# A change to a kernel

A Trainium2 kernel in Tile for eight cores. Each change is traced through the code before it is run; then its result is given, and at the end why.

## The inputs

From the reference program:

~~~python
D_MODEL = 1024
BATCH = 1
SEQ = 256
DEPTH = 2
N_A_LAYERS = max(1, DEPTH // 2)
N_B_LAYERS = DEPTH - N_A_LAYERS
D_RNN = D_MODEL
N_RG_BLOCKS = 8
RG_BW = D_RNN // N_RG_BLOCKS
CONV_WIDTH = 4
RG_C = 8.0
N_HEADS = 8
HEAD_DIM = 128
D_ATTN = N_HEADS * HEAD_DIM
MOBA_BLOCK = 256
MOBA_TOPK = 3
Q_CHUNK = 64
ROPE_THETA = 10000.0
EPS = 1e-6
NEG_INF = -1e30
kernel_name = "hawk_moba_yoco_hybrid"
_drawn_inputs = setup_float32
def setup_float32(seed: int = 0) -> dict:
    key = jax.random.key(0)
    ks = jax.random.split(key, 24)
    f32 = jnp.float32
    nA, nB = N_A_LAYERS, N_B_LAYERS
    def nrm(k, shape, scale):
        return jax.random.normal(k, shape, f32) * scale
    x = jax.random.normal(ks[0], (BATCH, SEQ, D_MODEL), f32)
    a_norm = 1.0 + nrm(ks[1], (nA, D_MODEL), 0.02)
    a_in_w = nrm(ks[2], (nA, D_MODEL, 2 * D_RNN), D_MODEL ** -0.5)
    a_conv_w = nrm(ks[3], (nA, CONV_WIDTH, D_RNN), CONV_WIDTH ** -0.5)
    a_conv_b = nrm(ks[4], (nA, D_RNN), 0.02)
    a_r_w = nrm(ks[5], (nA, N_RG_BLOCKS, RG_BW, RG_BW), RG_BW ** -0.5)
    a_r_b = nrm(ks[6], (nA, D_RNN), 0.02)
    a_i_w = nrm(ks[7], (nA, N_RG_BLOCKS, RG_BW, RG_BW), RG_BW ** -0.5)
    a_i_b = nrm(ks[8], (nA, D_RNN), 0.02)
    a_c = jax.random.uniform(ks[9], (nA, D_RNN), f32, 0.9, 0.999)
    a_base = a_c ** (1.0 / RG_C)
    a_lambda = jnp.log(a_base) - jnp.log1p(-a_base)
    a_out_w = nrm(ks[10], (nA, D_RNN, D_MODEL), D_RNN ** -0.5)
    kv_norm = 1.0 + nrm(ks[11], (D_MODEL,), 0.02)
    kv_w = nrm(ks[12], (D_MODEL, 2 * D_ATTN), D_MODEL ** -0.5)
    k_norm = 1.0 + nrm(ks[13], (HEAD_DIM,), 0.02)
    b_norm = 1.0 + nrm(ks[14], (nB, D_MODEL), 0.02)
    b_in_w = nrm(ks[15], (nB, D_MODEL, 2 * D_ATTN), D_MODEL ** -0.5)
    q_norm = 1.0 + nrm(ks[16], (nB, HEAD_DIM), 0.02)
    b_out_w = nrm(ks[17], (nB, D_ATTN, D_MODEL), D_ATTN ** -0.5)
    return {"x": x, "a_norm": a_norm, "a_in_w": a_in_w, "a_conv_w": a_conv_w, "a_conv_b": a_conv_b,
            "a_r_w": a_r_w, "a_r_b": a_r_b, "a_i_w": a_i_w, "a_i_b": a_i_b, "a_lambda": a_lambda,
            "a_out_w": a_out_w, "kv_norm": kv_norm, "kv_w": kv_w, "k_norm": k_norm,
            "b_norm": b_norm, "b_in_w": b_in_w, "q_norm": q_norm, "b_out_w": b_out_w}
def setup_float32(seed=0):
    import zlib
    import numpy as np
    out = dict(_drawn_inputs(seed))
    spreads = {}
    factors = {'a_norm': 6.02,
     'a_r_b': 8.0,
     'a_i_b': 8.0,
     'kv_norm': 8.0,
     'k_norm': 8.0,
     'b_norm': 8.0,
     'q_norm': 8.0}
    for name, (base, spread) in spreads.items():
        noise = np.random.default_rng([zlib.crc32(name.encode()), seed]).standard_normal(out[name].shape)
        drawn = base * np.exp(spread * noise) if base else spread * noise
        out[name] = __import__('jax').numpy.asarray(drawn.astype(out[name].dtype))
    for name, factor in factors.items():
        out[name] = (out[name] * factor).astype(out[name].dtype)
    return out
def setup_inputs():
    return {k: jnp.asarray(v).astype(jnp.bfloat16) for k, v in setup_float32(0).items()}
~~~

## The kernel

This version passes the check below. Lines that stand in the diff are not repeated here, as marked.

~~~python
import math
import numpy as np
import concourse.bass as bass
from concourse import mybir
BF = mybir.dt.bfloat16
HF = mybir.dt.float16
F32 = mybir.dt.float32
AF = mybir.ActivationFunctionType
ALU = mybir.AluOpType
P = 128
EPS = 1e-6
NEG = -1e30
RG_C = 8.0
SYNC = mybir.DependencyInfo(mybir.DependencyClass.Sync, mybir.DependencyReason.DATA)
def input_shard_spec():
    c = ("core_a", "core_b", "hbm")
    return {
        "a_conv_w": (None, None, c),
        "a_conv_b": (None, c),
        "a_r_w": (None, c, None, None),
        "a_r_b": (None, c),
        "a_i_w": (None, c, None, None),
        "a_i_b": (None, c),
        "a_lambda": (None, c),
        "a_out_w": (None, None, c),
        "b_out_w": (None, None, c),
    }
def rope_table():
    half = 64
    inv = 10000.0 ** (-np.arange(half, dtype=np.float32) / np.float32(half))
    ang = inv[:, None].astype(np.float32) * np.arange(256, dtype=np.float32)[None, :]
    ang = np.concatenate([ang, ang], axis=0)
    return np.stack([np.cos(ang), np.sin(ang)], axis=1).astype(np.float32)
def kernel(tc, ins, outs):
# ... lines 35 to 126 stand in the diff
    x2g = [st([P, 8, P], HF, f"x2g{t}") for t in range(2)]
    og = [st([P, P], HF, f"og{t}") for t in range(2)]
    ogg = [st([P, 8, P], HF, f"ogg{t}") for t in range(2)]
# ... lines 130 to 135 stand in the diff
        def gather(i, dst, src):
            inc = cc.remote_dma_broadcast_einops(
# ... lines 138 to 219 stand in the diff
        ti = st([P, 256], F32, "ti")
        tg = st([P, 2, P], F32, "tg")
# ... lines 222 to 230 stand in the diff
        V.tensor_tensor(w[:], a[:], a[:], ALU.mult)
        V.scalar_tensor_tensor(w[:], w[:], 1.0, tl[:], ALU.add, ALU.mult)
        for t in range(2):
            tt = slice(t * P, (t + 1) * P)
            S.activation(w[:, tt], w[:, tt], AF.Sqrt, scale=1.0 / 16)
        S.preload_act_table_set("natural_log_exp_and_others")
# ... lines 237 to 249 stand in the diff
            V.tensor_tensor_scan(
                hs[:, tt], a[:, tt], bt[:, tt],
                0.0 if t == 0 else hs[:, t * P - 1 : t * P], ALU.mult, ALU.add,
# ... lines 253 to 376 stand in the diff
                out[0, t * P : (t + 1) * P, :], obg[t][:].rearrange("p k n -> p (k n)")
            )
~~~

## The check

Each version is built for the chip and then run in the instruction-level simulator with its race detector on. The run must end, and the outputs must be finite and agree with the reference within bounds. A version can fail by a data race, a semaphore race, a deadlock, NaN or inf, wrong values, a read of memory that it has not written, or a refusal by the build. The simulator fills memory that was never written with NaN and refuses most reads of bytes that still belong to an earlier tile. Tile gives a tile its slot at its first write; tiles of one tag take their slots in the order in which the code first writes them, while other ready work may be reordered; a deadlock over slots is found when the kernel is built.

## Change 1, to the kernel above

~~~diff
--- before.py
+++ after.py
@@ -35,92 +35,17 @@
     nc = tc.nc
     tab_d = nc.inline_tensor(rope_table(), name="rope_tab")
     with tc.tile_pool(name="sb", bufs=1) as sb, tc.tile_pool(
-        name="ps", bufs=7, space=bass.MemoryType.PSUM
-    ) as pp, tc.tile_pool(name="psw", bufs=1, space=bass.MemoryType.PSUM) as pw:
+        name="ps", bufs=1, space=bass.MemoryType.PSUM
+    ) as pp:
         with tc.manual_schedule():
-            body(tc, nc, ins, outs[0], tab_d, sb, pp, pw)
-def body(tc, nc, ins, out, tab_d, sb, pp, pw):
-    def ps(shape, dt=F32):
-        return pp.tile(shape, dt, name="ps", tag="ps")
+            body(tc, nc, ins, outs[0], tab_d, sb, pp)
+def body(tc, nc, ins, out, tab_d, sb, pp):
+    def ps(bank, shape, dt=F32):
+        return pp.tile(shape, dt, name="ps_" + bank, tag=bank)
     def st(shape, dt, name):
         return sb.tile(shape, dt, name=name)
     V, S, G, PE, SY = nc.vector, nc.scalar, nc.gpsimd, nc.tensor, nc.sync
     x = ins["x"]
-    xt = [st([P, 1024], BF, f"x{t}") for t in range(2)]
-    wA = st([P, 2, 8, P], BF, "wA")
-    prmA = st([8, P], BF, "prmA")
-    prmB = st([8, P], BF, "prmB")
-    prmC = st([18, P], BF, "prmC")
-    rw = st([P, 2, P], BF, "rw")
-    SY.dma_start(xt[0][:], x[0, 0:P, :])
-    S.dma_start(prmA[:], ins["a_norm"][0].rearrange("(k p) -> k p", p=P))
-    SY.dma_start(xt[1][:], x[0, P : 2 * P, :])
-    SY.dma_start(prmB[0:4], ins["a_conv_w"][0])
-    acol = S.partition_id() * P
-    wa_src = ins["a_in_w"][0].rearrange("(k p) n -> p k n", p=P)
-    S.dma_start(wA[:, 0], wa_src[:, :, bass.ds(acol, P)])
-    SY.dma_start(rw[:, 0], ins["a_r_w"][0, 0])
-    SY.dma_start(rw[:, 1], ins["a_i_w"][0, 0])
-    for row, nm in ((4, "a_lambda"), (5, "a_r_b"), (6, "a_i_b"), (7, "a_conv_b")):
-        SY.dma_start(prmB[row : row + 1], ins[nm][:, :])
-    S.dma_start(wA[:, 1], wa_src[:, :, bass.ds(acol + 1024, P)])
-    S.preload_act_table_set("softplus")
-    col = SY.partition_id() * P
-    xc = st([P, 2, P], BF, "xc")
-    SY.dma_start(prmC[0:8], ins["kv_norm"].rearrange("(k p) -> k p", p=P))
-    SY.dma_start(prmC[8:16], ins["b_norm"][0].rearrange("(k p) -> k p", p=P))
-    SY.dma_start(prmC[16:17], ins["k_norm"][:].unsqueeze(0))
-    SY.dma_start(prmC[17:18], ins["q_norm"][:, :])
-    SY.dma_start(xc[:], x[0].rearrange("(t p) d -> p t d", p=P)[:, :, bass.ds(col, P)])
-    wAo = st([P, 8, P], BF, "wAo")
-    SY.dma_start(wAo[:], ins["a_out_w"][0].rearrange("(k p) n -> p k n", p=P))
-    W4r = st([P, 4, 8, P], BF, "W4r")
-    W4 = st([P, 4, 8, P], HF, "W4")
-    kv_src = ins["kv_w"].rearrange("(k p) n -> p k n", p=P)
-    b_src = ins["b_in_w"][0].rearrange("(k p) n -> p k n", p=P)
-    tab = st([P, 2, 256], F32, "tab")
-    SY.dma_start(W4r[:, 0], kv_src[:, :, bass.ds(col, P)])
-    SY.dma_start(tab[:], tab_d[:, :, :])
-    SY.dma_start(W4r[:, 1], b_src[:, :, bass.ds(col, P)])
-    ident = st([P, P], BF, "ident")
-    mask = st([P, P], BF, "mask")
-    rot = st([P, P], BF, "rot")
-    idh = st([P, P], HF, "idh")
-    ones = st([P, P], BF, "ones")
-    onef = st([P, 1], F32, "onef")
-    epsb = st([P, 1], F32, "epsb")
-    mhalf = st([P, 2], F32, "mhalf")
-    xbn = st([P, 4 + 256], HF, "xbn")
-    wrm = st([P, 512], BF, "wrm")
-    V.memset(ones[:], 1.0)
-    V.memset(wrm[:], 0.0)
-    V.memset(onef[:], 1.0)
-    V.memset(epsb[:], EPS)
-    V.memset(mhalf[:], -0.5)
-    V.memset(xbn[:, 0:4], 0.0)
-    G.memset(ident[:], 0.0)
-    G.affine_select(
-        ident[:], ident[:], pattern=[[-1, P]], base=0, channel_multiplier=1,
-        compare_op=ALU.not_equal, fill=1.0,
-    )
-    G.memset(mask[:], 0.0)
-    G.affine_select(
-        mask[:], mask[:], pattern=[[-1, P]], base=0, channel_multiplier=1,
-        compare_op=ALU.is_ge, fill=NEG,
-    )
-    G.memset(rot[:], 0.0)
-    G.affine_select(
-        rot[:], rot[:], pattern=[[-1, P]], base=-64, channel_multiplier=1,
-        compare_op=ALU.not_equal, fill=-1.0,
-    )
-    G.affine_select(
-        rot[:], rot[:], pattern=[[-1, P]], base=64, channel_multiplier=1,
-        compare_op=ALU.not_equal, fill=1.0,
-    )
-    wps = pw.tile([P, 512], F32, name="wps")
-    def warm(n, w=512):
-        for _ in range(n):
-            PE.matmul(wps[:, 0:w], ones[:], wrm[:, 0:w], start=True, stop=True)
     y = [st([P, P], HF, f"y{t}") for t in range(2)]
     yg = [st([P, 8, P], HF, f"yg{t}") for t in range(2)]
     x2b = [st([P, P], HF, f"x2b{t}") for t in range(2)]
@@ -130,6 +55,31 @@
     ob = [st([P, P], BF, f"ob{t}") for t in range(2)]
     obg = [st([P, 8, P], BF, f"obg{t}") for t in range(2)]
     bufs = yg + x2g + ogg + obg
+    xt = [st([P, 1024], BF, f"x{t}") for t in range(2)]
+    wA = st([P, 2, 8, P], BF, "wA")
+    prmA = st([8, P], BF, "prmA")
+    prmB = st([8, P], BF, "prmB")
+    prmC = st([18, P], BF, "prmC")
+    rw = st([P, 2, P], BF, "rw")
+    xc = st([P, 2, P], BF, "xc")
+    wAo = st([P, 8, P], BF, "wAo")
+    wBo = st([P, 8, P], BF, "wBo")
+    W4r = st([P, 4, 8, P], BF, "W4r")
+    W4 = st([P, 4, 8, P], HF, "W4")
+    tab = st([P, 2, 256], F32, "tab")
+    wa_src = ins["a_in_w"][0].rearrange("(k p) n -> p k n", p=P)
+    kv_src = ins["kv_w"].rearrange("(k p) n -> p k n", p=P)
+    b_src = ins["b_in_w"][0].rearrange("(k p) n -> p k n", p=P)
+    ident = st([P, P], BF, "ident")
+    mask = st([P, P], BF, "mask")
+    rot = st([P, P], BF, "rot")
+    idh = st([P, P], HF, "idh")
+    ones = st([P, P], BF, "ones")
+    onef = st([P, 1], F32, "onef")
+    mhalf = st([P, 2], F32, "mhalf")
+    epsb = st([P, 1], F32, "epsb")
+    xbn = st([P, 4 + 256], HF, "xbn")
+    wrm = st([P, 512], BF, "wrm")
     with tc.collective(
         replica_groups=[list(range(8))], shared_outs=[b[:] for b in bufs], sems=8
     ) as cc:
@@ -138,82 +88,141 @@
                 dst[:], src[:], remote_sem=cc.sems[i], repeat="R p f -> S p R f"
             )
             cc.wait_inc(cc.sems[i], inc, acquire=[dst[:]])
-            return cc.last_trigger
+        SY.dma_start(xt[0][:], x[0, 0:P, :])
+        S.preload_act_table_set("softplus")
+        S.dma_start(prmA[:], ins["a_norm"][0].rearrange("(k p) -> k p", p=P))
+        SY.dma_start(xt[1][:], x[0, P : 2 * P, :])
+        SY.dma_start(prmB[0:4], ins["a_conv_w"][0])
+        acol = S.partition_id() * P
+        S.dma_start(wA[:, 0], wa_src[:, :, bass.ds(acol, P)])
+        SY.dma_start(rw[:, 0], ins["a_r_w"][0, 0])
+        SY.dma_start(rw[:, 1], ins["a_i_w"][0, 0])
+        S.dma_start(wA[:, 1], wa_src[:, :, bass.ds(acol + 1024, P)])
+        col = SY.partition_id() * P
+        SY.dma_start(wAo[:], ins["a_out_w"][0].rearrange("(k p) n -> p k n", p=P))
+        SY.dma_start(W4r[:, 0], kv_src[:, :, bass.ds(col, P)])
+        SY.dma_start(W4r[:, 1], b_src[:, :, bass.ds(col, P)])
+        SY.dma_start(xc[:], x[0].rearrange("(t p) d -> p t d", p=P)[:, :, bass.ds(col, P)])
+        SY.dma_start(tab[:], tab_d[:, :, :])
+        SY.dma_start(W4r[:, 2, 0:4], b_src[:, 0:4, bass.ds(col + 1024, P)])
+        V.memset(ones[:], 1.0)
+        V.memset(wrm[:], 0.0)
+        V.memset(onef[:], 1.0)
+        V.memset(mhalf[:], -0.5)
+        V.memset(epsb[:], EPS)
+        V.memset(xbn[:, 0:4], 0.0)
+        G.memset(ident[:], 0.0)
+        G.affine_select(
+            ident[:], ident[:], pattern=[[-1, P]], base=0, channel_multiplier=1,
+            compare_op=ALU.not_equal, fill=1.0,
+        )
+        for row, nm in ((4, "a_lambda"), (5, "a_r_b"), (6, "a_i_b"), (7, "a_conv_b")):
+            G.dma_start(prmB[row : row + 1], ins[nm][:, :])
+        wps = ps("h", [P, 512])
+        def warm(n, w=512):
+            for _ in range(n):
+                PE.matmul(wps[:, 0:w], ones[:], wrm[:, 0:w], start=True, stop=True)
         warm(5)
         V.tensor_copy(idh[:], ident[:])
-        anp = ps([P, 8], BF)
-        PE.transpose(anp[:], prmA[:], ident[0:8, 0:8])
         an = st([P, 8], BF, "an")
-        V.tensor_copy(an[:], anp[:])
+        anf = st([P, 8], F32, "anf")
         xT = [st([P, 8, P], HF, f"xT{t}") for t in range(2)]
         ss = st([P, 2], F32, "ss")
         rs = st([P, 2], F32, "rs")
         dg = st([P, 2, P], HF, "dg")
-        rbc = st([P, 2, P], F32, "rbc")
-        rbc_ps = ps([P, 2, P])
         junk = st([P, 1024], BF, "junk")
-        for t in range(2):
-            xp = ps([P, 8, P], BF)
-            for k in range(8):
-                PE.transpose(xp[:, k], xt[t][:, k * P : (k + 1) * P], ident[:])
-            for h in range(2):
-                ks = slice(4 * h, 4 * h + 4)
-                V.tensor_tensor(
-                    xT[t][:, ks], xp[:, ks], an[:, ks].unsqueeze(2).to_broadcast([P, 4, P]), ALU.mult
-                )
-            S.activation(junk[:], xt[t][:], AF.Square, accum_out=ss[:, t : t + 1])
-        for t in range(2):
+        xp = [[ps("bcde"[2 * t + h], [P, 4, P], BF) for h in range(2)] for t in range(2)]
+        for k in range(8):
+            PE.transpose(xp[0][k // 4][:, k % 4], xt[0][:, k * P : (k + 1) * P], ident[:])
+            if k == 1:
+                anp = ps("a", [P, 8], BF)
+                PE.transpose(anp[:], prmA[:], ident[0:8, 0:8])
+        for k in range(8):
+            PE.transpose(xp[1][k // 4][:, k % 4], xt[1][:, k * P : (k + 1) * P], ident[:])
+        warm(2, 256)
+        def evac(t, h):
+            ks = slice(4 * h, 4 * h + 4)
+            V.tensor_tensor(
+                xT[t][:, ks], xp[t][h][:], an[:, ks].unsqueeze(2).to_broadcast([P, 4, P]), ALU.mult
+            )
+        def rstd(t):
             tt = slice(t, t + 1)
             V.tensor_scalar(ss[:, tt], ss[:, tt], 1.0 / 1024, EPS, ALU.mult, ALU.add)
             G.tensor_tensor(rs[:, tt], ss[:, tt], mhalf[:, tt], ALU.pow)
-        prB = ps([P, 8], BF)
-        PE.transpose(prB[:], prmB[:], ident[0:8, 0:8])
+        V.tensor_copy(an[:], anp[:])
+        V.tensor_copy(anf[:], anp[:])
+        evac(0, 0)
+        evac(0, 1)
+        for t in range(2):
+            S.activation(junk[:], xt[t][:], AF.Square, accum_out=ss[:, t : t + 1])
+        rstd(0)
+        evac(1, 0)
+        rstd(1)
+        V.tensor_scalar(dg[:, 0], ident[:], rs[:, 0:1], None, ALU.mult)
+        V.tensor_tensor(
+            xT[1][:, 4:6], xp[1][1][:, 0:2], an[:, 4:6].unsqueeze(2).to_broadcast([P, 2, P]), ALU.mult
+        )
+        for k in (6, 7):
+            S.activation(xT[1][:, k], xp[1][1][:, k - 4], AF.Copy, scale=anf[:, k : k + 1])
+        prB = ps("a", [P, 8], BF)
         prb = st([P, 8], F32, "prb")
         prh = st([P, 8], BF, "prh")
-        xb_ps = ps([P, 2, P])
-        for t in range(2):
-            for k in range(8):
-                PE.matmul(xb_ps[:, t], wA[:, 0, k], xT[t][:, k], start=k == 0, stop=k == 7)
-        for t in range(2):
-            V.tensor_scalar(dg[:, t], ident[:], rs[:, t : t + 1], None, ALU.mult)
-            PE.matmul(rbc_ps[:, t], ones[:], dg[:, t], start=True, stop=True)
+        rbc_ps = ps("f", [P, 2, P])
+        xb_ps = ps("g", [P, 2, P])
+        for k in range(8):
+            PE.matmul(xb_ps[:, 0], wA[:, 0, k], xT[0][:, k], start=k == 0, stop=k == 7)
+        PE.transpose(prB[:], prmB[:], ident[0:8, 0:8])
+        PE.matmul(rbc_ps[:, 0], ones[:], dg[:, 0], start=True, stop=True)
+        for k in range(8):
+            PE.matmul(xb_ps[:, 1], wA[:, 0, k], xT[1][:, k], start=k == 0, stop=k == 7)
+        V.tensor_copy(prh[:], prB[:])
+        V.tensor_scalar(dg[:, 1], ident[:], rs[:, 1:2], None, ALU.mult)
+        PE.matmul(rbc_ps[:, 1], ones[:], dg[:, 1], start=True, stop=True)
         V.tensor_copy(prb[:], prB[:])
-        V.tensor_copy(prh[:], prB[:])
+        rwk = st([P, 3, 4, P], HF, "rwk")
+        for k in range(4):
+            V.tensor_scalar(rwk[:, 0, k], rw[:, 0], prb[:, k : k + 1], None, ALU.mult)
+        rbc = st([P, 2, P], F32, "rbc")
+        sp = st([P, 1], F32, "sp")
         S.copy(rbc[:], rbc_ps[:])
-        sp = st([P, 1], F32, "sp")
         S.activation(sp[:], prb[:, 4:5], AF.Softplus, scale=-1.0)
         S.preload_act_table_set("exp_and_others")
-        rwk = st([P, 3, 4, P], HF, "rwk")
-        cwb = prh[:, 0:4].unsqueeze(2).to_broadcast([P, 4, P])
-        V.tensor_tensor(rwk[:, 0], rw[:, 0].unsqueeze(1).to_broadcast([P, 4, P]), cwb, ALU.mult)
         V.tensor_tensor(
             xbn[:, 4:260].rearrange("p (t f) -> p t f", t=2), xb_ps[:], rbc[:], ALU.mult
         )
-        ri_ps = ps([P, 2, 256])
-        cv_ps = ps([P, 256])
-        gb_ps = ps([P, 2])
-        for k in range(4):
-            PE.matmul(ri_ps[:, 0], rwk[:, 0, k], xbn[:, 1 + k : 257 + k], start=k == 0, stop=k == 3)
+        for k in range(4):
+            G.tensor_scalar(rwk[:, 2, k], ident[:], prb[:, k : k + 1], None, ALU.mult)
+        ri_ps = ps("b", [P, 2, 256])
+        gb_ps = ps("a", [P, 2])
         for g in range(2):
             PE.matmul(gb_ps[:, g : g + 1], rw[:, g], prh[:, 7:8], start=True, stop=True)
+        for k in range(4):
+            PE.matmul(ri_ps[:, 0], rwk[:, 0, k], xbn[:, 1 + k : 257 + k], start=k == 0, stop=k == 3)
         gb = st([P, 2], F32, "gb")
-        nsp4 = st([P, 2], F32, "nsp4")
+        sp4 = st([P, 1], F32, "sp4")
         V.tensor_tensor(gb[:], gb_ps[:], prb[:, 5:7], ALU.add)
         V.tensor_scalar(gb[:], gb[:], 0.5, None, ALU.mult)
-        V.tensor_scalar(nsp4[:, 0:1], sp[:], -RG_C / 2, None, ALU.mult)
-        V.tensor_scalar(nsp4[:, 1:2], sp[:], RG_C / 2, None, ALU.mult)
-        V.tensor_tensor(rwk[:, 1], rw[:, 1].unsqueeze(1).to_broadcast([P, 4, P]), cwb, ALU.mult)
-        V.tensor_tensor(rwk[:, 2], ident[:].unsqueeze(1).to_broadcast([P, 4, P]), cwb, ALU.mult)
-        for k in range(4):
-            PE.matmul(ri_ps[:, 1], rwk[:, 1, k], xbn[:, 1 + k : 257 + k], start=k == 0, stop=k == 3)
-        g_ps = ps([P, 2, P])
+        V.tensor_scalar(sp4[:], sp[:], RG_C / 2, None, ALU.mult)
+        for k in range(4):
+            V.tensor_scalar(rwk[:, 1, k], rw[:, 1], prb[:, k : k + 1], None, ALU.mult)
+        ii_ps = ps("c", [P, 256])
+        for k in range(4):
+            PE.matmul(ii_ps[:], rwk[:, 1, k], xbn[:, 1 + k : 257 + k], start=k == 0, stop=k == 3)
+        g_ps = ps("d", [P, 2, P])
+        cv_ps = ps("e", [P, 256])
         for t in range(2):
             for k in range(8):
                 PE.matmul(g_ps[:, t], wA[:, 1, k], xT[t][:, k], start=k == 0, stop=k == 7)
         for k in range(4):
             PE.matmul(cv_ps[:], rwk[:, 2, k], xbn[:, 1 + k : 257 + k], start=k == 0, stop=k == 3)
+        for row, nm in ((0, "kv_norm"), (8, "b_norm")):
+            src = ins[nm][:] if nm == "kv_norm" else ins[nm][0]
+            G.dma_start(prmC[row : row + 8], src.rearrange("(k p) -> k p", p=P))
+        G.dma_start(prmC[16:17], ins["k_norm"][:].unsqueeze(0))
+        G.dma_start(prmC[17:18], ins["q_norm"][:, :])
         gn = st([P, 2, P], F32, "gn")
         tr = st([P, 256], F32, "tr")
+        u = st([P, 256], F32, "u")
         a = st([P, 256], F32, "a")
         tl = st([P, 256], F32, "tl")
         w = st([P, 256], F32, "w")
@@ -222,9 +231,10 @@
         bt = st([P, 256], F32, "bt")
         hs = st([P, 256], F32, "hs")
         S.activation(tr[:], ri_ps[:, 0], AF.Tanh, bias=gb[:, 0:1], scale=0.5)
-        S.activation(a[:], tr[:], AF.Exp, bias=nsp4[:, 0:1], scale=nsp4[:, 0:1])
-        S.activation(tl[:], tr[:], AF.Tanh, bias=nsp4[:, 1:2], scale=nsp4[:, 1:2])
-        S.activation(ti[:], ri_ps[:, 1], AF.Tanh, bias=gb[:, 1:2], scale=0.5)
+        V.tensor_scalar(u[:], tr[:], 1.0, sp4[:], ALU.add, ALU.mult)
+        S.activation(ti[:], ii_ps[:], AF.Tanh, bias=gb[:, 1:2], scale=0.5)
+        S.activation(a[:], u[:], AF.Exp, scale=-1.0)
+        S.activation(tl[:], u[:], AF.Tanh)
         V.tensor_tensor(gn[:], g_ps[:], rbc[:], ALU.mult)
         S.activation(tg[:], gn[:], AF.Tanh, scale=0.5)
         S.preload_act_table_set("sqrt_and_others")
@@ -237,13 +247,16 @@
         V.tensor_scalar(bt[:], cv_ps[:], prb[:, 7:8], None, ALU.add)
         V.scalar_tensor_tensor(bt[:], ti[:], 1.0, bt[:], ALU.add, ALU.mult)
         V.scalar_tensor_tensor(gn[:], tg[:], 1.0, gn[:], ALU.add, ALU.mult)
-        prC = ps([P, 18], BF)
+        warm(12)
+        prC = ps("a", [P, 18], BF)
         PE.transpose(prC[:], prmC[:], ident[0:18, 0:18])
-        prc = st([P, 18], BF, "prc")
-        prf = st([P, 2], F32, "prf")
+        prc = st([P, 18], F32, "prc")
         V.tensor_copy(prc[:], prC[:])
-        V.tensor_copy(prf[:, 0:1], prC[:, 16:17])
-        V.tensor_scalar(prf[:, 1:2], prC[:, 17:18], 1.0 / math.sqrt(P), None, ALU.mult)
+        V.tensor_scalar(prc[:, 17:18], prc[:, 17:18], 1.0 / math.sqrt(P), None, ALU.mult)
+        x2p = [ps("eg"[t], [P, P]) for t in range(2)]
+        for t in range(2):
+            PE.matmul(x2p[t][:], xc[:, t], ident[:], start=True, stop=False)
+        warm(6)
         for t in range(2):
             tt = slice(t * P, (t + 1) * P)
             V.tensor_tensor(bt[:, tt], bt[:, tt], w[:, tt], ALU.mult)
@@ -253,124 +266,219 @@
             )
             yi = V.tensor_tensor(y[t][:], hs[:, tt], gn[:, t], ALU.mult)
             gather(t, yg[t], y[t])
-        d = SY.dma_start(W4r[:, 2], kv_src[:, :, bass.ds(col + 1024, P)])
+        d = SY.dma_start(W4r[:, 2, 4:8], b_src[:, 4:8, bass.ds(col + 1024, P)])
         tc.add_manual_dep(d.ins, yi.ins.name, SYNC, reason="send first")
-        def fold(z, c0):
-            V.tensor_tensor(
-                W4[:, z], W4r[:, z], prc[:, c0 : c0 + 8].unsqueeze(2).to_broadcast([P, 8, P]), ALU.mult
-            )
-        CG = [st([P, 2, P], F32, f"CG{t}") for t in range(2)]
-        SG = [st([P, 2, P], F32, f"SG{t}") for t in range(2)]
-        for t in range(2):
+        G.memset(mask[:], 0.0)
+        G.affine_select(
+            mask[:], mask[:], pattern=[[-1, P]], base=0, channel_multiplier=1,
+            compare_op=ALU.is_ge, fill=NEG,
+        )
+        G.memset(rot[:], 0.0)
+        G.affine_select(
+            rot[:], rot[:], pattern=[[-1, P]], base=-64, channel_multiplier=1,
+            compare_op=ALU.not_equal, fill=-1.0,
+        )
+        G.affine_select(
+            rot[:], rot[:], pattern=[[-1, P]], base=64, channel_multiplier=1,
+            compare_op=ALU.not_equal, fill=1.0,
+        )
+        def foldv(z, k, c0):
+            V.tensor_scalar(W4[:, z, k], W4r[:, z, k], prc[:, c0 + k : c0 + k + 1], None, ALU.mult)
+        def folds(z, k, c0):
+            S.activation(W4[:, z, k], W4r[:, z, k], AF.Copy, scale=prc[:, c0 + k : c0 + k + 1])
+        for k in range(8):
+            foldv(0, k, 0)
+        for k in range(8):
+            folds(1, k, 8)
+        for t in range(2):
+            for k in range(8):
+                PE.matmul(x2p[t][:], wAo[:, k], yg[t][:, k], start=False, stop=k == 7)
+            if t == 0:
+                warm(2)
+            xi = S.copy(x2b[t][:], x2p[t][:])
+            gather(2 + t, x2g[t], x2b[t])
+        for k in range(8):
+            foldv(2, k, 8)
+        d = SY.dma_start(W4r[:, 3], kv_src[:, :, bass.ds(col + 1024, P)])
+        tc.add_manual_dep(d.ins, xi.ins.name, SYNC, reason="send first")
+        SY.dma_start(wBo[:], ins["b_out_w"][0].rearrange("(k p) n -> p k n", p=P))
+        warm(4)
+        def pair(shape, dt, nm):
+            return [st(shape, dt, f"{nm}{t}") for t in range(2)]
+        sq = pair([P, 8, P], HF, "sq")
+        usq = pair([P, 2, P], BF, "usq")
+        t1 = pair([P, 2, P], HF, "t1")
+        t2 = pair([P, 2, P], HF, "t2")
+        mes = pair([P, P], BF, "mes")
+        rr = pair([P, 2, P], F32, "rr")
+        rxb = pair([P, P], F32, "rxb")
+        kqn = pair([P, 2, P], HF, "kqn")
+        ve = pair([P, P], HF, "ve")
+        gx = pair([P, P], F32, "gx")
+        ge = pair([P, P], F32, "ge")
+        gs = pair([P, P], F32, "gs")
+        mx = pair([P, 1], F32, "mx")
+        den = pair([P, 1], F32, "den")
+        rd = pair([P, 1], F32, "rd")
+        rx = pair([P, 1], F32, "rx")
+        pr = pair([P, 2, P], HF, "pr")
+        dp = pair([P, P], HF, "dp")
+        pT = pair([P, 2, P], HF, "pT")
+        kq = [ps("ba"[t], [P, 2, P]) for t in range(2)]
+        ms, un, rp, gv, sc, pp_, op = ([None, None] for _ in range(7))
+        def mm_kq(t, z):
+            for k in range(8):
+                PE.matmul(kq[t][:, z], W4[:, z, k], x2g[t][:, k], start=k == 0, stop=k == 7)
+        def do_sq(t):
+            V.tensor_tensor(sq[t][:], x2g[t][:], x2g[t][:], ALU.mult)
+        def mm_ms(t):
+            ms[t] = ps("ch"[t], [P, P + 1])
+            for k in range(8):
+                PE.matmul(ms[t][:, 0:P], ones[:], sq[t][:, k], start=k == 0, stop=k == 7)
+        def do_mes(t):
+            V.tensor_scalar(mes[t][:], ms[t][:, 0:P], EPS / 1024, EPS * EPS, ALU.mult, ALU.add)
+        def do_usq(t):
+            S.activation(usq[t][:], kq[t][:], AF.Square)
+        def do_t(t, dst, c):
             for z in range(2):
-                for T, c in ((CG, 0), (SG, 1)):
-                    G.tensor_scalar(
-                        T[t][:, z], tab[:, c, t * P : (t + 1) * P], prf[:, z : z + 1], None, ALU.mult
-                    )
-        fold(0, 0)
-        fold(1, 8)
-        for t in range(2):
-            x2p = ps([P, P])
-            PE.matmul(x2p[:], xc[:, t], ident[:], start=True, stop=False)
-            warm(4)
-            for k in range(8):
-                PE.matmul(x2p[:], wAo[:, k], yg[t][:, k], start=False, stop=k == 7)
-            xi = S.copy(x2b[t][:], x2p[:])
-            gather(2 + t, x2g[t], x2b[t])
-        fold(2, 0)
-        d = SY.dma_start(W4r[:, 3], b_src[:, :, bass.ds(col + 1024, P)])
-        tc.add_manual_dep(d.ins, xi.ins.name, SYNC, reason="send first")
-        wBo = st([P, 8, P], BF, "wBo")
-        SY.dma_start(wBo[:], ins["b_out_w"][0].rearrange("(k p) n -> p k n", p=P))
-        warm(5)
-        kqn = [st([P, 2, P], HF, f"kqn{t}") for t in range(2)]
-        ve = [st([P, P], HF, f"ve{t}") for t in range(2)]
-        gs = [st([P, P], F32, f"gs{t}") for t in range(2)]
-        for t in range(2):
-            sq = st([P, 8, P], HF, f"sq{t}")
-            V.tensor_tensor(sq[:], x2g[t][:], x2g[t][:], ALU.mult)
-            kq = ps([P, 2, P])
-            for z in range(2):
-                for k in range(8):
-                    PE.matmul(kq[:, z], W4[:, z, k], x2g[t][:, k], start=k == 0, stop=k == 7)
-            msb = ps([P, P])
-            for k in range(8):
-                PE.matmul(msb[:], ones[:], sq[:, k], start=k == 0, stop=k == 7)
-            usq = st([P, 2, P], BF, f"usq{t}")
-            S.activation(usq[:], kq[:], AF.Square)
-            t1 = st([P, 2, P], HF, f"t1{t}")
-            t2 = st([P, 2, P], HF, f"t2{t}")
-            mes = st([P, P], BF, f"mes{t}")
-            V.tensor_tensor(t1[:], kq[:], CG[t][:], ALU.mult)
-            V.tensor_tensor(t2[:], kq[:], SG[t][:], ALU.mult)
-            V.tensor_scalar(mes[:], msb[:], EPS / 1024, EPS * EPS, ALU.mult, ALU.add)
-            un = ps([P, 2, P])
-            PE.matmul(un[:], ones[:], usq[:], start=True, stop=False)
-            PE.matmul(un[:], ones[:], mes[:].unsqueeze(1).to_broadcast([P, 2, P]), start=False, stop=True)
-            rr = st([P, 2, P], F32, f"rr{t}")
-            S.activation(rr[:], un[:], AF.Ln, scale=1.0 / P)
-            S.activation(rr[:], rr[:], AF.Exp, scale=-0.5)
-            rp = ps([P, 2, P])
-            PE.matmul(rp[:], ident[:], t1[:], start=True, stop=False)
-            PE.matmul(rp[:], rot[:], t2[:], start=False, stop=True)
-            V.tensor_tensor(kqn[t][:], rp[:], rr[:], ALU.mult)
-            if t == 0:
-                fold(3, 8)
-            gv = ps([P, 2, P])
-            rxb = st([P, P], F32, f"rxb{t}")
-            S.activation(rxb[:], msb[:], AF.Ln, scale=1.0 / 1024, bias=epsb[:])
-            S.activation(rxb[:], rxb[:], AF.Exp, scale=-0.5)
-            for k in range(8):
-                PE.matmul(gv[:, 1], x2g[t][:, k], W4[:, 2, k], start=k == 0, stop=k == 7)
+                V.scalar_tensor_tensor(
+                    dst[t][:, z], kq[t][:, z], prc[:, 16 + z : 17 + z],
+                    tab[:, c, t * P : (t + 1) * P], ALU.mult, ALU.mult,
+                )
+        def mm_un(t):
+            un[t] = ps("dc"[t], [P, 2, P])
+            PE.matmul(un[t][:], ones[:], mes[t][:].unsqueeze(1).to_broadcast([P, 2, P]), start=True, stop=False)
+            PE.matmul(un[t][:], ones[:], usq[t][:], start=False, stop=True)
+        def do_rr(t):
+            S.activation(rr[t][:], un[t][:], AF.Ln, scale=1.0 / P)
+            S.activation(rr[t][:], rr[t][:], AF.Exp, scale=-0.5)
+        def do_rx(t):
+            S.activation(rxb[t][:], ms[t][:, 0:P], AF.Ln, scale=1.0 / 1024, bias=epsb[:])
+            S.activation(rxb[t][:], rxb[t][:], AF.Exp, scale=-0.5)
+        def mm_rp(t):
+            rp[t] = ps("e", [P, 2, P])
+            PE.matmul(rp[t][:], ident[:], t1[t][:], start=True, stop=False)
+            PE.matmul(rp[t][:], rot[:], t2[t][:], start=False, stop=True)
+        def do_kqn(t):
+            V.tensor_tensor(kqn[t][:], rp[t][:], rr[t][:], ALU.mult)
+        def mm_rx(t):
+            PE.matmul(ms[t][:, P : P + 1], rxb[t][0:1, :], onef[0:1, :], start=True, stop=True)
+        def mm_g(t):
+            gv[t] = ps("fb"[t], [P, 2, P])
+            for k in range(8):
+                PE.matmul(gv[t][:, 0], W4[:, 2, k], x2g[t][:, k], start=k == 0, stop=k == 7)
+        def mm_v(t):
+            for k in range(8):
+                PE.matmul(gv[t][:, 1], x2g[t][:, k], W4[:, 3, k], start=k == 0, stop=k == 7)
+        def mm_sc(t):
             n = t + 1
-            sc = ps([P, 256])
-            PE.matmul(sc[:, t * P : n * P], ident[:], mask[:], start=True, stop=False)
-            PE.matmul(sc[:, t * P : n * P], kqn[t][:, 1], kqn[t][:, 0], start=False, stop=True)
+            sc[t] = ps("gc"[t], [P, 2, P])
+            PE.matmul(sc[t][:, t], ident[:], mask[:], start=True, stop=False)
+            PE.matmul(sc[t][:, t], kqn[t][:, 1], kqn[t][:, 0], start=False, stop=True)
             if t:
-                PE.matmul(sc[:, 0:P], kqn[t][:, 1], kqn[0][:, 0], start=True, stop=True)
-            rxp = ps([P, 1])
-            PE.matmul(rxp[:], rxb[0:1, :], onef[0:1, :], start=True, stop=True)
-            for k in range(8):
-                PE.matmul(gv[:, 0], W4[:, 3, k], x2g[t][:, k], start=k == 0, stop=k == 7)
-            mx = st([P, 1], F32, f"mx{t}")
-            V.reduce_max(mx[:], sc[:, 0 : n * P], axis=mybir.AxisListType.X, negate=True)
-            pr = st([P, 2, P], HF, f"pr{t}")
-            den = st([P, 1], F32, f"den{t}")
+                PE.matmul(sc[t][:, 0], kqn[t][:, 1], kqn[0][:, 0], start=True, stop=True)
+        def do_mx(t):
+            V.reduce_max(
+                mx[t][:], sc[t][:, 0 : t + 1].rearrange("p j f -> p (j f)"),
+                axis=mybir.AxisListType.X, negate=True,
+            )
+        def do_p(t):
             S.activation(
-                pr[:, 0:n].rearrange("p j f -> p (j f)"), sc[:, 0 : n * P], AF.Exp,
-                bias=mx[:], accum_out=den[:],
-            )
-            rx = st([P, 1], F32, f"rx{t}")
-            V.tensor_copy(rx[:], rxp[:])
-            S.activation(ve[t][:], gv[:, 1], AF.Copy, scale=rx[:])
-            gx = st([P, P], F32, f"gx{t}")
-            ge = st([P, P], F32, f"ge{t}")
-            rd = st([P, 1], F32, f"rd{t}")
-            dp = st([P, P], HF, f"dp{t}")
-            V.reciprocal(rd[:], den[:])
-            V.tensor_scalar(dp[:], idh[:], rd[:], None, ALU.mult)
-            pT_ps = ps([P, 2, P])
-            for j in range(n):
-                PE.matmul(pT_ps[:, j], pr[:, j], dp[:], start=True, stop=True)
-            pT = st([P, 2, P], HF, f"pT{t}")
-            V.tensor_copy(pT[:, 0:n], pT_ps[:, 0:n])
-            V.tensor_tensor(gx[:], gv[:, 0], rxb[:], ALU.mult)
-            G.tensor_scalar(ge[:], gx[:], -80.0, None, ALU.max)
-            S.activation(ge[:], ge[:], AF.Exp, scale=-1.0)
-            S.activation(ge[:], ge[:], AF.Ln, bias=1.0)
-            S.activation(ge[:], ge[:], AF.Exp, scale=-1.0)
-            G.tensor_tensor(gs[t][:], gx[:], ge[:], ALU.mult)
-            op = ps([P, P])
-            for j in range(n):
-                PE.matmul(op[:], ve[j][:], pT[:, j], start=j == 0, stop=j == n - 1)
-            V.tensor_tensor(og[t][:], op[:], gs[t][:], ALU.mult)
+                pr[t][:, 0 : t + 1], sc[t][:, 0 : t + 1], AF.Exp, bias=mx[t][:], accum_out=den[t][:]
+            )
+        def do_dp(t):
+            V.reciprocal(rd[t][:], den[t][:])
+            V.tensor_scalar(dp[t][:], idh[:], rd[t][:], None, ALU.mult)
+        def mm_pT(t):
+            pp_[t] = ps("da"[t], [P, 2, P])
+            for j in range(t + 1):
+                PE.matmul(pp_[t][:, j], pr[t][:, j], dp[t][:], start=True, stop=True)
+        def do_pT(t):
+            V.tensor_copy(pT[t][:, 0 : t + 1], pp_[t][:, 0 : t + 1])
+        def do_gx(t):
+            V.tensor_tensor(gx[t][:], gv[t][:, 0], rxb[t][:], ALU.mult)
+            V.tensor_scalar(ge[t][:], gx[t][:], -80.0, None, ALU.max)
+        def do_ge(t):
+            S.activation(ge[t][:], ge[t][:], AF.Exp, scale=-1.0)
+            S.activation(ge[t][:], ge[t][:], AF.Ln, bias=1.0)
+            S.activation(ge[t][:], ge[t][:], AF.Exp, scale=-1.0)
+        def do_gs(t):
+            V.tensor_tensor(gs[t][:], gx[t][:], ge[t][:], ALU.mult)
+        def do_ve(t):
+            V.tensor_copy(rx[t][:], ms[t][:, P : P + 1])
+            S.activation(ve[t][:], gv[t][:, 1], AF.Copy, scale=rx[t][:])
+        def mm_pv(t):
+            op[t] = ps("ge"[t], [P, P])
+            for j in range(t + 1):
+                PE.matmul(op[t][:], ve[j][:], pT[t][:, j], start=j == 0, stop=j == t)
+        def do_og(t):
+            V.tensor_tensor(og[t][:], op[t][:], gs[t][:], ALU.mult)
             gather(4 + t, ogg[t], og[t])
-        for t in range(2):
-            fp = ps([P, P])
-            PE.matmul(fp[:], x2b[t][:], idh[:], start=True, stop=False)
-            for k in range(8):
-                PE.matmul(fp[:], ogg[t][:, k], wBo[:, k], start=False, stop=k == 7)
-            S.copy(ob[t][:], fp[:])
+        do_sq(0)
+        mm_kq(0, 0)
+        mm_ms(0)
+        mm_kq(0, 1)
+        do_mes(0)
+        do_usq(0)
+        do_t(0, t1, 0)
+        do_t(0, t2, 1)
+        mm_kq(1, 0)
+        mm_un(0)
+        do_rr(0)
+        mm_kq(1, 1)
+        mm_rp(0)
+        do_rx(0)
+        do_sq(1)
+        do_kqn(0)
+        mm_ms(1)
+        do_usq(1)
+        mm_sc(0)
+        mm_g(0)
+        mm_rx(0)
+        do_t(1, t1, 0)
+        do_mx(0)
+        do_p(0)
+        do_mes(1)
+        do_t(1, t2, 1)
+        mm_un(1)
+        do_rr(1)
+        do_dp(0)
+        mm_rp(1)
+        mm_pT(0)
+        do_rx(1)
+        do_gx(0)
+        do_ge(0)
+        do_pT(0)
+        for k in range(8):
+            foldv(3, k, 0)
+        do_kqn(1)
+        mm_v(0)
+        mm_sc(1)
+        do_mx(1)
+        do_p(1)
+        do_gs(0)
+        do_ve(0)
+        mm_g(1)
+        mm_v(1)
+        mm_pv(0)
+        do_og(0)
+        mm_rx(1)
+        do_dp(1)
+        do_gx(1)
+        do_ve(1)
+        do_ge(1)
+        mm_pT(1)
+        do_pT(1)
+        do_gs(1)
+        mm_pv(1)
+        do_og(1)
+        fp = [ps("fb"[t], [P, P]) for t in range(2)]
+        for t in range(2):
+            PE.matmul(fp[t][:], x2b[t][:], idh[:], start=True, stop=False)
+        for t in range(2):
+            for k in range(8):
+                PE.matmul(fp[t][:], ogg[t][:, k], wBo[:, k], start=False, stop=k == 7)
+            S.copy(ob[t][:], fp[t][:])
             gather(6 + t, obg[t], ob[t])
         for t in range(2):
             SY.dma_start(
~~~

### Trace

1. The diff, hunk by hunk.
- Pools: seven rotating "ps" slots plus one "psw" bank become eight tags "a" to "h" with `bufs=1`. The helper is now `ps(bank, shape)`.
- Tiles and DMAs: `st` calls move up. Loads move inside the collective; prmB rows 4..7 and the prmC rows go to the G queue.
- Front: anp on a; xp on b, c, d, e; prB on a; rbc_ps f; xb_ps g; wps h; anf is new.
- Gates: ri_ps b, ii_ps c, g_ps d, cv_ps e, gb_ps a; `u` and `sp4` replace `nsp4`.
- Middle: prC a, x2p e/g, folds per k, W4 indices 2 and 3 exchanged.
- Tail: helpers `mm_*` and `do_*` interleave t=0 and t=1 by an explicit list; fp on f/b.

2. PSUM space. There are eight tags with one buffer each. The largest tile is `[P, 2, 256]` F32, 2048 bytes, one bank. `ms` is 129 F32, 516 bytes, padded to a bank. Eight banks are used of eight, so space fits.

3. Front banks in first-write order. Tag a: anp is read by the copies to `an` and `anf`, then prB is written. prB is read into `prh` and `prb`, and both copies precede the `gb_ps` matmuls. gb_ps is read by the add into `gb`, before prC. Tags b to e: `evac(0,0)`, `evac(0,1)`, `evac(1,0)`, the half-tile multiply and the two S copies end the xp tiles before ri_ps, ii_ps, g_ps and cv_ps. Does PE need something queued behind itself? `rbc_ps[:, 1]` needs `dg[:, 1]`, whose V chain goes back to `rstd(1)` and the input, not to a later matmul. No cycle appears here.

4. Gate arithmetic. `u = (tr + 1) * sp4`, with `sp4 = sp * 4`. Previously Exp had argument `-4 sp * tr - 4 sp`, which is `-u`; Tanh had `4 sp * tr + 4 sp`, which is `u`. Both are the same. `prb` is F32, and column 4 feeds Softplus before `sp4` is formed.

5. Norm columns and weight slots. prmC rows 0..7 and 8..15, 16 and 17 are written by G DMAs before the prC transpose. W4r slot 0 is kv column, slot 1 b column, slot 2 b column + 1024 in halves 0:4 and 4:8, slot 3 kv column + 1024. `foldv(2, k, 8)` uses b_norm and `foldv(3, k, 0)` uses kv_norm. `mm_g` uses slot 2, the gate; `mm_v` uses slot 3, the value. The exchange is consistent. Column 17 of prc carries 1/sqrt(128), and `16 + z` gives k for z=0 and q for z=1.

6. Open accumulations. `x2p[t]` starts on e and g, with `warm(6)` on h and later `warm(2)` also on h. The Trainium skill's PSUM page says a first matmul clears the bits of its own 2 KiB bank only, so the x2p sums survive. cv_ps and xb_ps are read earlier in the text than x2p starts. The Trainium skill's PSUM page also says the clear leaves data alone, so `mm_rx` starting in column 128 of the ms bank keeps columns 0..127 readable. These close.

7. Tail tags, t=0 then t=1, in order of first write:
- a: kq[1], pp_[1]. kq[1] ends at `do_t(1, t2, 1)`, well before `mm_pT(1)`.
- b: kq[0], gv[1], fp[1]. kq[0] ends at `do_t(0, t2, 1)`; gv[1] ends at `do_ve(1)`.
- c: ms[0], un[1], sc[1], from `"ch"[0]`, `"dc"[1]`, `"gc"[1]`.
- d: un[0], pp_[0]. un[0] ends at `do_rr(0)`.
- e: rp[0], rp[1], op[1]. Each `do_kqn` precedes the next writer.
- f: gv[0], fp[0]. gv[0] ends at `do_ve(0)`.
- g: sc[0], op[0]. sc[0] ends at `do_p(0)`.
- h: wps, ms[1]. The last `warm(4)` precedes `mm_ms(1)`.
Tag c needs a closer look.

8. Is ms[0] finished when un[1] takes bank c? Its accessors are `mm_ms(0)`, `do_mes(0)`, `do_rx(0)`, `mm_rx(0)` (writes column 128), and inside `do_ve(0)`: `V.tensor_copy(rx[t][:], ms[t][:, P : P + 1])`. The list reads, in order: `mm_rx(0)`, `do_t(1, t1, 0)`, `do_mx(0)`, `do_p(0)`, `do_mes(1)`, `do_t(1, t2, 1)`, `mm_un(1)`, `do_rr(1)`, ..., `do_kqn(1)`, `mm_v(0)`, `mm_sc(1)`, `do_mx(1)`, `do_p(1)`, `do_gs(0)`, `do_ve(0)`. The copy out of ms[0] therefore comes after the first write of un[1]. There is one slot, so the first matmul of `mm_un(1)` has to wait for that copy.

9. Can the copy run ahead of what waits on un[1]? The copy is on the vector queue, which the Trainium skill's TensorE page calls strict FIFO. Before it on that queue stands `do_kqn(1)`: `V.tensor_tensor(kqn[t][:], rp[t][:], rr[t][:], ALU.mult)`. That needs `rr[1]`, which `do_rr(1)` makes from `un[1]`. The ring is: un[1] waits for the release of ms[0]; the release waits for the rx copy; the copy waits behind `do_kqn(1)`; `do_kqn(1)` waits for rr[1]; rr[1] waits for un[1].

10. The ring also closes through PE. `mm_rp(1)`, `mm_pT(0)`, `mm_v(0)` and `mm_sc(1)` stand behind the blocked `mm_un(1)` in the PE stream. Already `do_pT(0)`, ahead of the copy on the vector queue, needs `mm_pT(0)`, which is behind `mm_un(1)`. So there are two independent ways in which the copy cannot be reached.

11. Could a scheduler lift the copy? Its data is ready once `mm_rx(0)` has run, and that matmul precedes `mm_un(1)`. A reordering scheduler could issue the copy early and avoid the ring. The kernel wraps the body in `with tc.manual_schedule():`, whose name indicates that the written order is kept, and the call list is written as an explicit schedule. On that reading the copy stays behind. The builder's treatment is not printed, so some chance of escape remains.

12. Was this a hazard before? Previously rxp had its own tile, with `V.tensor_copy(rx[:], rxp[:])` inside the same trip, and seven slots rotated. The new sharing of column 128 in ms lengthens the life of ms[0] to `do_ve(0)`. For ms[1] on h no later tile follows, so t=1 is unaffected.

13. Remaining places. `mask` and `rot` are now filled by G after the y gathers, but before `mm_rp(0)` and `mm_sc(0)`. `onef` and `epsb` are filled at the front. No G instruction takes a PSUM operand: `rwk[:, 2]` uses ident and prb, both SBUF. The gathers keep semaphores 0 to 7, one each. `wBo` is loaded before the final matmuls.

14. Weighing. Arithmetic, weight mapping, PSUM size and the other tags close. The fault is bank c: un[1] is first written while ms[0] still has a reader that stands behind un[1]'s own consumers. In written order this is a certain cycle over slots, which the build would find. Only a reordering of the rx copy would save it. The forecast is a deadlock.

Verdict before the run: it deadlocks (chance of passing: 17 in 100).

### Result

The version deadlocked.

~~~text
concourse.bass_interp.DeadlockException: Deadlock detected!
Tile ps_c_580 (needed by I-581, InstMatmult from kernel.py::350) is waiting for a slot of tag 'c' of pool 'ps' (bufs=1); all of that tag's slots are held by ps_c_499.
If the tiles on a line above must be live at the same time, raise bufs= for their tag or give some of them another tag.
Core 0, ins I-582, InstMatmult from kernel.py::351 deadlocked waiting for instruction I-581, InstMatmult from kernel.py::350 to start in instruction I-582
Core 0, ins I-583, InstActivation from kernel.py::353 deadlocked waiting for instruction I-582, InstMatmult from kernel.py::351 to complete in instruction I-583
Core 0, ins I-584, InstActivation from kernel.py::354 deadlocked waiting for instruction I-583, InstActivation from kernel.py::353 to complete in instruction I-584
Core 0, ins I-588, InstMatmult from kernel.py::360 deadlocked waiting for instruction I-582, InstMatmult from kernel.py::351 to start in instruction I-588
Core 0, ins I-589, InstMatmult from kernel.py::361 deadlocked waiting for instruction I-588, InstMatmult from kernel.py::360 to start in instruction I-589
Core 0, ins I-591, InstMatmult from kernel.py::395 deadlocked waiting for instruction I-589, InstMatmult from kernel.py::361 to start in instruction I-591
Core 0, ins I-592, InstActivation from kernel.py::356 deadlocked waiting for instruction I-584, InstActivation from kernel.py::354 to start in instruction I-592
Core 0, ins I-593, InstActivation from kernel.py::357 deadlocked waiting for instruction I-592, InstActivation from kernel.py::356 to complete in instruction I-593
Core 0, ins I-596, InstActivation from kernel.py::402 deadlocked waiting for instruction I-593, InstActivation from kernel.py::357 to start in instruction I-596
Core 0, ins I-597, InstActivation from kernel.py::403 deadlocked waiting for instruction I-596, InstActivation from /op
~~~

## Trying a fix

Steps 8 to 10 found this: `ps_c_580` is un[1], first written by I-581, and `ps_c_499` is ms[0], kept by the rx copy in `do_ve(0)`. A repair must put that copy before `mm_un(1)`; placed in `mm_rx`, it directly follows its producer.

~~~diff
--- before.py
+++ after.py
@@ -364,4 +364,5 @@
         def mm_rx(t):
             PE.matmul(ms[t][:, P : P + 1], rxb[t][0:1, :], onef[0:1, :], start=True, stop=True)
+            V.tensor_copy(rx[t][:], ms[t][:, P : P + 1])
         def mm_g(t):
             gv[t] = ps("fb"[t], [P, 2, P])
@@ -406,5 +407,4 @@
             V.tensor_tensor(gs[t][:], gx[t][:], ge[t][:], ALU.mult)
         def do_ve(t):
-            V.tensor_copy(rx[t][:], ms[t][:, P : P + 1])
             S.activation(ve[t][:], gv[t][:, 1], AF.Copy, scale=rx[t][:])
         def mm_pv(t):
~~~

Every access of ms[0] now precedes `mm_un(1)`, and the copy needs only `mm_rx(0)` and work written earlier. On all eight tags the old tile's last access then precedes the next tile's first write, so no second slot ring is expected. No tile or byte is added. The remaining risk is a fault that the deadlock hid, such as the three-dimensional `accum_out` activation in `do_p`, or a numeric bound. Chance of passing: 88 in 100.

The patched version passed the check.

The run confirms that taking the copy inside `mm_rx` ends the wait on tag `c`, and that no fault behind it stops the check; the patched version was not run on a chip. The patch cures the fault and keeps the banks. It gives up some freedom: on VectorE the copy stands ahead of `do_t(1, t1, 0)`, which waits for `mm_rx(0)` through it. Directly after `do_t(1, t2, 1)` would also serve by the code. For t=1 the move is not needed for this fault, since no later tile follows ms[1] on tag `h`. The try's "must" was too strong: the message also names another tag for some of the tiles as a remedy.

## Why change 1 failed

With `bufs=1` an earlier tile holds the only slot of its tag until every accessor of that tile is done. Under `tc.manual_schedule()`, which keeps the written order on each engine, an accessor must therefore not stand, on its engine, behind work that needs the tag's next tile. The rule comes from the slot wait in the message and the written order that `tc.manual_schedule()` keeps on each engine. Before the change `rxp` was a tile of its own, read in the same trip, and the tag had seven slots.

On a chip. The build stops while the instructions are being ordered, so no program exists and nothing reaches a chip.

The trace in hindsight. Steps 8 and 9 decided it, and step 10's second path, through `mm_pT(0)`, also appears in the message as I-591. Step 10's count of two ways is not complete. The message's I-596 shows a further path that steps 9 and 10 omit: `do_ge(0)` behind `do_rr(1)` on ScalarE, needed by `do_gs(0)` ahead of the copy.

Step 11 rested on a guess about `tc.manual_schedule()`. The result settles that the copy was not lifted out of the written order. The patched version has the same tags and banks, which supports the closing of the other tags in step 7.

To carry over. When a rewrite under `tc.manual_schedule()` gives each PSUM tag one slot and interleaves two iterations by hand, find the last accessor of every tile on each engine, including the reader of a small column parked in a shared bank. Check that on its in-order engine nothing ahead of that accessor depends on the next tile of the tag.
